# A change to a kernel

A Trainium2 kernel in raw Bass. Each change is traced through the code before it is run; then its result is given, and at the end why.

## The inputs

From the reference program:

~~~python
D_MODEL = 1024
BATCH = 1
SEQ = 1024
DEPTH = 2
ROPE_THETA = 10000.0
NORM_EPS = 1e-6
Q_BLOCK = 128
DIFF_HEADS = 4
DIFF_HEAD_DIM = 64
DIFF_QK_WIDTH = DIFF_HEADS * 2 * DIFF_HEAD_DIM
DIFF_WIDTH = DIFF_HEADS * 2 * DIFF_HEAD_DIM
DIFF_SUBLN_EPS = 1e-5
MLA_HEADS = 4
MLA_NOPE_DIM = 64
MLA_ROPE_DIM = 32
MLA_V_DIM = 64
MLA_Q_RANK = 256
MLA_KV_RANK = 128
MLA_WIDTH = MLA_HEADS * MLA_V_DIM
RET_HEADS = 4
RET_QK_DIM = 64
RET_V_DIM = 64
RET_CHUNK = 128
RET_QK_WIDTH = RET_HEADS * RET_QK_DIM
RET_WIDTH = RET_HEADS * RET_V_DIM
RET_GN_EPS = 1e-6
MIX_WIDTH = DIFF_WIDTH + MLA_WIDTH + RET_WIDTH
IN_SIZES = (DIFF_QK_WIDTH, DIFF_QK_WIDTH, DIFF_WIDTH,
            MLA_Q_RANK, MLA_KV_RANK, MLA_ROPE_DIM,
            RET_QK_WIDTH, RET_QK_WIDTH, RET_WIDTH, RET_WIDTH)
IN_COLS = sum(IN_SIZES)
FFN_HIDDEN = -(-8 * D_MODEL // (3 * 256)) * 256
kernel_name = "hybrid_diff_mla_retention_block"
_drawn_inputs = setup_inputs
def setup_inputs(seed: int = 0) -> dict:
    key = jax.random.key(seed)
    ks = jax.random.split(key, 24)
    f32 = jnp.float32
    L = DEPTH
    def dense(k, shape, fan_in):
        return jax.random.normal(k, shape, f32) * (fan_in ** -0.5)
    def gain(k, shape):
        return 1.0 + 0.01 * jax.random.normal(k, shape, f32)
    x = jax.random.normal(ks[0], (BATCH, SEQ, D_MODEL), f32)
    positions = (jnp.arange(SEQ, dtype=jnp.int32)[None, :]
                 + jax.random.randint(ks[1], (BATCH, 1), 0, 1024, dtype=jnp.int32))
    return {
        "x": x,
        "positions": positions,
        "attn_norm": gain(ks[2], (L, D_MODEL)),
        "w_in": dense(ks[3], (L, D_MODEL, IN_COLS), D_MODEL),
        "diff_lam_q1": 0.1 * jax.random.normal(ks[4], (L, DIFF_HEAD_DIM), f32),
        "diff_lam_k1": 0.1 * jax.random.normal(ks[5], (L, DIFF_HEAD_DIM), f32),
        "diff_lam_q2": 0.1 * jax.random.normal(ks[6], (L, DIFF_HEAD_DIM), f32),
        "diff_lam_k2": 0.1 * jax.random.normal(ks[7], (L, DIFF_HEAD_DIM), f32),
        "diff_subln": gain(ks[8], (L, 2 * DIFF_HEAD_DIM)),
        "mla_q_norm": gain(ks[9], (L, MLA_Q_RANK)),
        "mla_w_uq": dense(ks[10], (L, MLA_Q_RANK, MLA_HEADS * (MLA_NOPE_DIM + MLA_ROPE_DIM)), MLA_Q_RANK),
        "mla_kv_norm": gain(ks[11], (L, MLA_KV_RANK)),
        "mla_w_ukv": dense(ks[12], (L, MLA_KV_RANK, MLA_HEADS * (MLA_NOPE_DIM + MLA_V_DIM)), MLA_KV_RANK),
        "ret_gn_w": gain(ks[13], (L, RET_WIDTH)),
        "ret_gn_b": 0.01 * jax.random.normal(ks[14], (L, RET_WIDTH), f32),
        "w_out": dense(ks[15], (L, MIX_WIDTH, D_MODEL), MIX_WIDTH),
        "ffn_norm": gain(ks[16], (L, D_MODEL)),
        "w_gate": dense(ks[17], (L, D_MODEL, FFN_HIDDEN), D_MODEL),
        "w_up": dense(ks[18], (L, D_MODEL, FFN_HIDDEN), D_MODEL),
        "w_down": dense(ks[19], (L, FFN_HIDDEN, D_MODEL), FFN_HIDDEN),
        "final_norm": gain(ks[20], (D_MODEL,)),
    }
def setup_inputs(seed=0):
    import zlib
    import numpy as np
    out = dict(_drawn_inputs(seed))
    spreads = {}
    factors = {'attn_norm': 3.706,
     'diff_subln': 7.842,
     'mla_q_norm': 8.0,
     'mla_kv_norm': 8.0,
     'ret_gn_w': 8.0,
     'ret_gn_b': 8.0,
     'ffn_norm': 6.233,
     'final_norm': 5.914}
    for name, (base, spread) in spreads.items():
        noise = np.random.default_rng([zlib.crc32(name.encode()), seed]).standard_normal(out[name].shape)
        drawn = base * np.exp(spread * noise) if base else spread * noise
        out[name] = jnp.asarray(drawn.astype(out[name].dtype))
    for name, factor in factors.items():
        out[name] = (out[name] * factor).astype(out[name].dtype)
    return out
~~~

## The kernel

This version passes the check below. Parts that the changes do not touch are left out, as marked.

~~~python
import math
from contextlib import ExitStack
import numpy as np
import concourse.bass as bass
from concourse import mybir
F32 = mybir.dt.float32
F32R = mybir.dt.float32r
I32 = mybir.dt.int32
ALU = mybir.AluOpType
ACT = mybir.ActivationFunctionType
AX_X = mybir.AxisListType.X
P = 128
DEPTH = 2
SEQ = 1024
D = 1024
T = SEQ // P
KD = D // P
DESC = range(T - 1, -1, -1)
DIFF_HEADS, DIFF_DIM = 4, 64
MLA_HEADS, NOPE, ROPE, MLA_V = 4, 64, 32, 64
# ... lines 21 to 27 left out
KH = KD // 2
DIFF_W = DIFF_HEADS * 2 * DIFF_DIM
# ... lines 30 to 35 left out
MIX_RET = DIFF_W + MLA_HEADS * MLA_V
# ... lines 37 to 41 left out
Z_MLA, Z_RET, Z_UNITS = 4 * T, 5 * T, 7 * T
ROPE_RET = 4 * T
ATT_UNITS = DIFF_HEADS * T + MLA_HEADS * T
def groups_of_four(t):
# ... lines 46 to 52 stand in the diff
    return [u for u in (a + T - 1,) if 0 <= u < DIFF_HEADS * T]
def mla_roped(u):
    return 1 if u < 2 else 2 if u < 6 else 3
def mla_scaled(u):
    return u // 4 + 1
DIFF_STEPS = range(-T, DIFF_HEADS * T + 2)
def diff_rings():
    ring, after = 2 * KD, {}
    for a in DIFF_STEPS:
        if 0 <= a - 1 < DIFF_HEADS * T:
            ring += groups_of_four(T - 1 - (a - 1) % T)
        for u in diff_transposes(a):
            ring += 1
            after[u] = ring
    return after
# ... lines 68 to 74 stand in the diff
    inv_sum=ATT_UNITS, lam_ratio=DIFF_HEADS * T, p_ready=DIFF_HEADS * T, pv_done=ATT_UNITS, o_free=ATT_UNITS,
    o_sq=DIFF_HEADS * T, o_ms=3 * DIFF_HEADS * T, o_rr=DIFF_HEADS * T, o_out=ATT_UNITS,
    mix_out0=8 * ATT_UNITS, mix_out1=8 * ATT_UNITS,
    m_sq=T, m_sq2=T, m_ms=2, m_rstd=2, m_kab=2, m_krope=3, u_done=T, m_nope=T, m_vhi=T, m_qab=T, u_free=T,
# ... lines 79 to 131 left out
def hybrid_block_kernel(nc, x, positions, attn_norm, w_in, diff_lam_q1, diff_lam_k1, diff_lam_q2, diff_lam_k2,
# ... lines 133 to 141 left out
    KB = 1024
    HT, WSLOT, XREG, EREG, MREG, CREG = 0, 64 * KB, 128 * KB, 160 * KB, 176 * KB, 200 * KB
    def sb(name, shape, dt, at):
        return nc.alloc_sbuf_tensor_at(name, shape, dt, offset=base + at)
# ... lines 146 to 151 left out
    slots = [WSLOT, WSLOT + 32 * KB]
    w_diff = [weight(f"w_diff{i}", [P, KD, 3 * P], slots[i]) for i in range(2)]
    w_mla = weight("w_mla", [P, KD, MLA_COLS], slots[0])
    w_uq = weight("w_uq", [P, Q_RANK // P, MLA_HEADS * MLA_QK], slots[1])
    w_ukv = weight("w_ukv", [P, MLA_HEADS * (NOPE + MLA_V)], slots[1] + 8 * KB)
    w_ret = weight("w_ret", [P, KD, 4 * P], slots[0])
    w_o = [weight(f"w_o{i}", [P, KD, 512], slots[i]) for i in range(2)]
    fw = [{name: weight(f"fw{m}_{name}", [P, KH, P], (slots[0], XREG + 16 * KB)[m] + 4 * KB * i)
           for i, name in enumerate(("a11", "s2", "a12", "s3", "s1", "a22", "s4"))} for m in range(2)]
    fw_a21 = [sb(f"fw_a21_{m}", [P, KH, P], F32, slots[0] + (28 + 2 * m) * KB) for m in range(2)]
    X = sb("X", [P, T, D], F32, XREG)
# ... lines 163 to 169 left out
    mk_hi = sb("mk_hi", [MLA_QK, SEQ], F32R, XREG + 8 * KB)
    mk_lo = sb("mk_lo", [MLA_QK, SEQ], F32R, XREG + 12 * KB)
    m_v = sb("m_v", [P, T, MLA_HEADS, 2, MLA_V], F32R, XREG + 16 * KB)
    pt_hi = sb("pt_hi", [P, T, P], F32R, EREG)
# ... lines 174 to 181 stand in the diff
    d_mx = [sb(f"d_mx{i}", [P, P], F32, MREG + 22 * KB + 512 * i) for i in range(2)]
    d_sum = [sb(f"d_sum{i}", [P, P], F32, MREG + 20 * KB + 512 * i) for i in range(2)]
    m_sum = [sb(f"m_sum{i}", [P, MLA_V], F32, slots[1] + 8 * KB + 256 * i) for i in range(2)]
    square_out = sb("square_out", [P, P], F32, MREG + 17 * KB)
    m_q = sb("m_q", [P, T, MLA_HEADS, MLA_QK], F32, MREG)
    m_k = sb("m_k", [P, T, MLA_HEADS, MLA_QK], F32, MREG + 12 * KB)
    m_z = sb("m_z", [P, T, MLA_COLS], F32, slots[1] + 16 * KB)
    ct_hi = [sb(f"ct_hi{i}", [P, 3, P], F32R, slots[1] + (12, 29)[i] * KB) for i in range(2)]
    ct_lo = [sb(f"ct_lo{i}", [P, 3, P], F32R, slots[1] + (12, 29)[i] * KB + 1536) for i in range(2)]
    mk_a = sb("mk_a", [P, T, 2, 16], F32, EREG + 11 * KB)
    mk_b = sb("mk_b", [P, T, 2, 16], F32, EREG + 15 * KB)
    mq_a = sb("mq_a", [P, MLA_HEADS, 2, 16], F32, EREG + 5120)
    mq_b = sb("mq_b", [P, MLA_HEADS, 2, 16], F32, EREG + 5632)
    m_square = sb("m_square", [P, Q_RANK], F32, MREG + 21 * KB)
    decay = sb("decay", [P, RET_PAIRS, 2 * P], F32, EREG)
    gn_w = sb("gn_w", [P, RET_W], F32, EREG + 2 * KB)
    gn_b = sb("gn_b", [P, RET_W], F32, EREG + 3 * KB)
    rt_hi = [sb(f"rt_hi{i}", [P, 3, P], F32R, HT + 12 * KB + 1536 * i) for i in range(3)]
    rt_lo = [sb(f"rt_lo{i}", [P, 3, P], F32R, HT + 17 * KB + 1536 * i) for i in range(3)]
    rk_hi = [sb(f"rk_hi{i}", [P, P], F32R, EREG + 10 * KB + 512 * i) for i in range(2)]
    rk_lo = [sb(f"rk_lo{i}", [P, P], F32R, EREG + 11 * KB + 512 * i) for i in range(2)]
    rv = [sb(f"rv{i}", [P, 2, 2, RET_DIM], F32R, HT + (22 + i) * KB) for i in range(5)]
    r_z = [sb(f"r_z{n}", [P, 4 * P], F32, slots[1] + (16 + 2 * n) * KB if n < T else
# ... lines 205 to 227 left out
    low, high = slice(0, KH), slice(KH, KD)
# ... lines 229 to 268 left out
    ident = keep("ident", [P, P])
# ... lines 270 to 316 left out
    assert taken[0] <= 184, taken[0]
    assert base + at[0] <= nc.sbuf_usable_end, at[0] - CREG
# ... lines 319 to 321 left out
    with ctx:
        ctx.enter_context(nc.allow_non_contiguous_dma(reason="columns of gains and positions, a few KB"))
        banks = ctx.enter_context(nc.psum_tensor("banks", [P, 8, 512], F32))
        S = {name: ctx.enter_context(nc.semaphore(name)) for name in PER}
# ... lines 326 to 328 left out
        SCORE = [banks[:, 0:2, :].rearrange("p b n -> p (b n)"), banks[:, 2:4, :].rearrange("p b n -> p (b n)")]
        Z_BANK, O_BANK = 4, 7
        def z_bank(u):
            return O_BANK if u < T and u % 2 else Z_BANK
        TR_BANKS = (5, 6)
        NORM_BANKS = (4, 5, 6, 7)
        RET_INNER, RET_STATE, RET_OUT = (0, 1), 7, (2, 3)
        def tokens(t, n=1):
            return slice(t * P, (t + n) * P)
        def tile_of(unit):
            return T - 1 - unit % T
        DIFF_UNITS = DIFF_HEADS * T
        qk_ring = diff_rings()
        MLA_UNITS = MLA_HEADS * T
        MLA_STEPS = range(MLA_UNITS + 3)
        RET_UNITS = RET_PAIRS * T
        ret_unit_at = {(7 if n < T else 13) + n: n for n in range(RET_UNITS)}
        ROUND_RET = (0, 17)
        FINAL_POOL = 4
        NORM_TILES = (4, 5, 6, 7, 0, 1, 2, 3)
        def slot(chunk):
# ... lines 350 to 352 left out
        def _(sp):
            sp.dma_start(consts[:], const_dram).then_inc(S["const_in"], 16)
            sp.dma_start(ident[:], const_dram[:, C_IDENT:C_IDENT + P]).then_inc(S["const_in"], 16)
# ... lines 356 to 363 left out
            with sp.Fori(0, DEPTH) as L:
# ... lines 365 to 426 left out
                sp.wait_ge(S["pv_done"], L * PER["pv_done"] + ATT_UNITS)
# ... lines 428 to 435 left out
                sp.sem_inc(S["passed"], 1)
                sp.wait_ge(S["tr_done"], L * PER["tr_done"] + RING - 2 * 2 * KD - RET_UNITS + T + 2)
                load_out(1)
                sp.wait_ge(S["x_saved"], L * PER["x_saved"] + 16)
                sp.sem_inc(S["passed"], 1)
                for half in range(2):
                    sp.wait_ge(S["tr_done"], L * PER["tr_done"] + RING - NORM2_RINGS - 2 * KD + (half + 1) * KD)
# ... lines 443 to 462 left out
                sp.sem_inc(S["passed"], 1)
                sp.wait_ge(S["tr_done"], L * PER["tr_done"] + RING)
# ... lines 465 to 531 left out
        def _(pe):
# ... lines 533 to 535 left out
            def products(bank, pairs, first=True, last=True, resumes=False):
                mm = None
                for i, (lhsT, rhs) in enumerate(pairs):
                    mm = pe.matmul(bank, lhsT, rhs, start=first and i == 0, stop=last and i == len(pairs) - 1,
# ... lines 540 to 543 left out
            with pe.Fori(0, DEPTH) as L:
                ring, freed = [0], [0]
# ... lines 546 to 549 left out
                def take_ring(n_banks=2):
                    r = ring[0]
                    if r - n_banks + 1 > freed[0]:
                        pe.wait_ge(S["tr_free"], L * PER["tr_free"] + r - n_banks + 1)
                    ring[0] += 1
                    return banks[:, (TR_BANKS if n_banks == 2 else NORM_BANKS)[r % n_banks], :]
# ... lines 556 to 562 left out
                def project(u, t, chunk, w, n, parts=(0, 1)):
# ... lines 564 to 571 left out
                    for part in parts:
                        pairs = [pair for k in range(part * KD // 2, (part + 1) * KD // 2) for pair in
                                 split((ht_hi[:, k, tokens(t)], ht_lo[:, k, tokens(t)]), (w[0][:, k, :], w[1][:, k, :]))]
                        mm = products(bank, pairs, first=part == 0, last=part == 1)
# ... lines 576 to 585 left out
                def diff_transpose(u):
# ... lines 587 to 590 left out
                    tr.then_inc(S["tr_done"], 1)
                    assert qk_ring[u] == ring[0]
                def diff_scores(a):
                    t = tile_of(a)
                    if a % T == 0:
                        pe.wait_ge(S["tr_free"], L * PER["tr_free"] + qk_ring[a + T - 1])
                    for m in range(2):
# ... lines 598 to 600 left out
                        for c in range(0, (t + 1) * P, 512):
# ... lines 602 to 604 left out
                            mm = products(SCORE[m][:, c:c + n], [(dq_hi[:, m, tokens(t)], keys), (dq_lo[:, m, tokens(t)], keys)],
                                          last=not diagonal)
                        mm = pe.matmul(SCORE[m][:, tokens(t)], ident_r[:], mask_r[:], start=False, stop=True)
                        mm.then_inc(S["s_done"], 1)
                def weighted(bank, hi, lo, v, width):
                    for kb, v_kb in enumerate(v):
                        pe.matmul(bank[:, 0:2 * width], hi[:, kb, :], v_kb.rearrange("p c d -> p (c d)"), start=kb == 0, stop=False)
                        mm = pe.matmul(bank[:, 0:width], lo[:, kb, :], v_kb[:, 0, :], start=False, stop=kb == len(v) - 1)
                    mm.then_inc(S["pv_done"], 1)
                def transpose_probs(tile, t):
                    for b in range(0, t + 1, 4):
# ... lines 616 to 618 left out
                        tr.then_inc(S["tr_done"], 1)
# ... lines 620 to 625 left out
                def diff_output(a):
# ... lines 627 to 629 left out
                    if a >= 1:
                        pe.wait_ge(S["o_free"], L * PER["o_free"] + a)
                    if p_ring[a] > freed[0]:
                        pe.wait_ge(S["tr_free"], L * PER["tr_free"] + p_ring[a])
# ... lines 634 to 636 left out
                def mla_transpose_latents(u):
# ... lines 638 to 641 left out
                    tr.then_inc(S["tr_done"], 1)
                    ct_ring[u] = ring[0]
                ct_ring = {}
                def mla_up(u):
# ... lines 646 to 650 left out
                    if u == 0:
                        pe.wait_ge(S["s_exp"], L * PER["s_exp"] + 2 * DIFF_HEADS * T)
                    pe.wait_ge(S["tr_free"], L * PER["tr_free"] + ct_ring[u])
# ... lines 654 to 679 left out
                def mla_transpose(u):
# ... lines 681 to 687 left out
                    pe.transpose(bank[0:MLA_QK, P:2 * P], m_k[:, T - 1 - t, h, :], ident[:]).then_inc(S["tr_done"], 1)
                    mqk_ring[u] = ring[0]
                mqk_ring, mp_ring = {}, {}
                def mla_scores(a):
                    t = tile_of(a)
                    j = 2 * DIFF_UNITS + a
                    if a % T == 0:
                        pe.wait_ge(S["tr_free"], L * PER["tr_free"] + mqk_ring[a + T - 1])
# ... lines 696 to 703 left out
                def mla_probs(a):
                    if 0 <= a < MLA_UNITS:
                        pe.wait_ge(S["s_exp"], L * PER["s_exp"] + 2 * DIFF_UNITS + a + 1)
                        transpose_probs(mexpo[a % 2], tile_of(a))
                        mp_ring[a] = ring[0]
                def mla_output(a):
                    if not 0 <= a < MLA_UNITS:
                        return
                    h, t = a // T, tile_of(a)
                    pe.wait_ge(S["o_free"], L * PER["o_free"] + DIFF_UNITS + a)
# ... lines 714 to 720 stand in the diff
                    if u < T + 2:
                        mla_up(u - 2)
                    if u >= 4:
                        mla_transpose(u - 4)
# ... lines 725 to 730 left out
                for a in MLA_STEPS:
                    if a < MLA_UNITS and a % T:
                        mla_scores(a)
                    ret_project(a, 0)
                    mla_probs(a - 1)
                    ret_project(a, 1)
# ... lines 737 to 742 stand in the diff
                    n = p * T + t
                    pe.wait_ge(S["r_xz"], L * PER["r_xz"] + n + 1)
                    bank = take_ring()
                    pe.transpose(bank[:, tokens(0)], r_rot[n][:, 0:2, :].rearrange("p a d -> p (a d)"), ident[:])
                    pe.transpose(bank[:, tokens(1)], r_rot[n][:, 2:4, :].rearrange("p a d -> p (a d)"), ident[:])
                    pe.transpose(bank[:, tokens(2)], r_xzt[n % 3][:, 0:2, :].rearrange("p a d -> p (a d)"), ident[:])\
                        .then_inc(S["tr_done"], 1)
                    ret_ready[n] = ring[0]
                ret_ready = {}
                def ret_inner(p, t):
                    n = p * T + t
                    pe.wait_ge(S["tr_free"], L * PER["tr_free"] + ret_ready[n])
# ... lines 755 to 757 left out
                    for j in range(2):
                        at_ = slice(64 * j, 64 * j + 64)
                        mm = products(banks[:, RET_INNER[j], 0:P], split((hi[at_, 1, :], lo[at_, 1, :]), (hi[at_, 0, :], lo[at_, 0, :])))
                    mm.then_inc(S["ri_done"], 1)
# ... lines 762 to 770 left out
                def ret_output(p, t):
# ... lines 772 to 780 left out
                    for j in range(2):
# ... lines 782 to 785 left out
                        for i, (hi, lo, sides) in enumerate(operands):
                            pe.matmul(banks[:, RET_OUT[j], 0:P].rearrange("p (c d) -> p c d", c=2), hi, sides, start=i == 0, stop=False)
                            mm = pe.matmul(banks[:, RET_OUT[j], 0:64], lo, sides[:, 0, :], start=False, stop=i == len(operands) - 1)
                    mm.then_inc(S["ro_done"], 1)
                pe.wait_ge(S["s_exp"], L * PER["s_exp"] + PER["s_exp"])
                pe.wait_ge(S["o_free"], L * PER["o_free"] + PER["o_free"])
# ... lines 792 to 817 left out
                def transpose_last_tile():
                    pe.wait_ge(S["n_xn"], L * PER["n_xn"] + 2 * T)
                    for c in range(2):
# ... lines 821 to 823 left out
                        tr.then_inc(S["tr_done"], 1)
                    assert ring[0] == RING
                def gate_up(g, has_before):
                    for m in range(2):
                        order = gu_order(not has_before and m == 0)
                        for i, p in enumerate(order):
# ... lines 830 to 851 left out
                            if not has_before and m == 1 and p == 1:
                                pe.wait_ge(S["tr_free"], L * PER["tr_free"] + RING - 1)
# ... lines 854 to 862 left out
                for i in range(DN_STEPS):
# ... lines 864 to 876 left out
                    for j in range(4):
                        mm = products(banks[:, (4 if p in (6, 7, 4) else 0) + j, :],
# ... lines 879 to 882 left out
        def _(act):
# ... lines 884 to 890 left out
            with act.Fori(0, DEPTH) as L:
                ring = [0]
# ... lines 893 to 971 left out
                def diff_exponentials(a):
                    if 0 <= a < DIFF_UNITS:
                        for m in range(2):
                            if a >= 2:
                                act.wait_ge(S["pv_done"], L * PER["pv_done"] + a - 1)
# ... lines 977 to 985 left out
                def mla_high(u):
# ... lines 987 to 989 left out
                    act.activation(ct_hi[u % 2][:].rearrange("p b n -> p (b n)"), banks[:, TR_BANKS[r % 2], 0:3 * P], ACT.Copy).then_inc(S["tr_hi"], 1)
                def mla_up(u):
                    t = tile_of(u)
                    act.wait_ge(S["u_done"], L * PER["u_done"] + u + 1)
                    if u == 5:
                        act.wait_ge(S["mix_out0"], L * PER["mix_out0"] + 16 * DIFF_HEADS * T // 2)
                        act.wait_ge(S["mix_out1"], L * PER["mix_out1"] + 16 * DIFF_HEADS * T // 2)
                    qb = banks[:, 2 * (u % 2), 0:MLA_HEADS * MLA_QK].rearrange("p (h d) -> p h d", h=MLA_HEADS)
                    kvb = banks[:, 2 * (u % 2) + 1, :].rearrange("p (h d) -> p h d", h=MLA_HEADS)
                    act.activation(m_v[:, t, :, 0, :], kvb[:, :, NOPE:], ACT.Copy).then_inc(S["m_vhi"], 1)
# ... lines 1000 to 1028 left out
                def mla_qk(u):
# ... lines 1030 to 1033 left out
                    act.activation(mk_hi[:, tokens(t)], bank[:, P:2 * P], ACT.Copy).then_inc(S["tr_hi"], 1)
# ... lines 1035 to 1050 left out
                def ret_scaled(n):
                    act.wait_ge(S["rope_sum"], L * PER["rope_sum"] + ROPE_RET + n + 1)
                    if n >= 3:
                        act.wait_ge(S["tr_done"], L * PER["tr_done"] + ret_ring + n - 2)
# ... lines 1055 to 1069 left out
                def ret_high(n):
# ... lines 1071 to 1073 left out
                    act.activation(rt_hi[n % 3][:].rearrange("p b n -> p (b n)"), banks[:, TR_BANKS[r % 2], 0:3 * P], ACT.Copy)\
                        .then_inc(S["tr_hi"], 1)
# ... lines 1076 to 1084 left out
                for a in MLA_STEPS:
                    if 0 <= a - 1 < MLA_UNITS:
                        high_probs(DIFF_UNITS + a - 1, tile_of(a - 1), mpt_hi[(a - 1) % 2], 1)
                    if 0 <= a < MLA_UNITS:
                        exponentials(2 * DIFF_UNITS + a, mexpo[a % 2][:, 0:(tile_of(a) + 1) * P], a, 0, tile_of(a))
                    if a in ret_unit_at:
# ... lines 1091 to 1096 stand in the diff
                        if 0 <= a - ROUND_RET[p] < PARTS:
                            weights(CH_RET + p, [a - ROUND_RET[p]])
                    if a > MLA_UNITS:
                        n = a - MLA_UNITS - 1
# ... lines 1101 to 1124 left out
                def evict_rows(dst, blocks, n=512):
                    for k in blocks:
                        r = round_ring()
                        st = act.activation(dst[:, k % KH, 0:n], banks[:, NORM_BANKS[r % 4], 0:n], ACT.Copy, scale=ffn_gain[:, k:k + 1])
                        st.then_inc(S["tr_free"], 1)
# ... lines 1130 to 1132 left out
                for t in range(T):
                    square_rows(1, t, t, "out_add", T + t + 1)
                    if t == T - 3:
                        act.wait_ge(S["x_kept0"], L * PER["x_kept0"] + PER["x_kept0"])
                        evict_rows(f11, range(KH))
                        act.wait_ge(S["tr_free"], L * PER["tr_free"] + RING - NORM2_RINGS + KH)
                        h_high(1, f11[:])
                    if t == T - 2:
                        evict_rows(f21, range(KH, KD))
                        act.wait_ge(S["tr_free"], L * PER["tr_free"] + RING - NORM2_RINGS + 2 * KH)
                        h_high(2, f21[:])
                def evict_last_tile():
# ... lines 1145 to 1153 left out
                    act.wait_ge(S["tr_free"], L * PER["tr_free"] + RING - 1)
# ... lines 1155 to 1234 left out
        def _(dve):
            dve.sem_inc(S["x_done"], X_CREDIT)
            dve.sem_inc(S["db_sum"], SUM_CREDIT)
# ... lines 1238 to 1250 left out
            table_step(dve.tensor_scalar(turns[:], ang[:], 1.0 / (2 * math.pi), magic, ALU.mult, ALU.add))
            table_step(dve.tensor_scalar(turns[:], turns[:], magic, None, ALU.subtract))
            left = 2 * math.pi
            for bits in (5, 13, 30, 50):
                part = round(left * 2.0 ** bits) / 2.0 ** bits
                left -= part
                table_step(dve.scalar_tensor_tensor(red[:], turns[:], -part, ang[:] if bits == 5 else red[:], ALU.mult, ALU.add))
            top = float(np.nextafter(np.float32(math.pi), np.float32(0)))
            table_step(dve.tensor_scalar(red[:], red[:], top, -top, ALU.min, ALU.max))
            table_step(dve.scalar_tensor_tensor(cosarg[:], red[:], -1.0, red[:], ALU.mult, ALU.max))
# ... lines 1261 to 1270 stand in the diff
                        dve.wait_ge(S["n_rstd"], L * PER["n_rstd"] + roots)
                        dve.tensor_scalar(halves[t // 4][:, t % 4, :], X[:, t, :], row_rstd[:, t:t + 1], None, ALU.mult)\
                            .then_inc(S["n_xn"], 1)
                def low_rows(half, gain, blocks=range(KD)):
                    for k in blocks:
# ... lines 1276 to 1279 left out
                        if gain is None:
                            lo = dve.tensor_tensor(ht_lo[:, k, at_], bank, hi, ALU.subtract)
                        else:
                            lo = dve.scalar_tensor_tensor(ht_lo[:, k, at_], bank, gain[:, k:k + 1], hi, ALU.mult, ALU.subtract)
                        lo.then_inc(S["tr_free"], 1)
# ... lines 1285 to 1288 left out
                low_rows(1, attn_gain, range(4, KD))
                low_rows(0, attn_gain)
                for m in range(2):
                    if m:
                        dve.wait_ge(S["lam"], L * PER["lam"] + 1)
                    dve.tensor_tensor_reduce(lam_prod[:], lam_vec[:, 2 * m, :], lam_vec[:, 2 * m + 1, :], 1.0, 0.0, ALU.mult,
                                             ALU.add, lam_sum[:, m:m + 1]).then_inc(S["lam"], 1)
                dve.wait_ge(S["lam"], L * PER["lam"] + 3)
                dve.tensor_tensor(neg_lam[:], lam_exp[:, 1:2], lam_exp[:, 0:1], ALU.subtract).then_inc(S["lam"], 1)
                dve.wait_ge(S["lam"], L * PER["lam"] + 4)
                dve.tensor_tensor(neg_lam[:], neg_lam[:], lam_const[:, 0:1], ALU.subtract)
                dve.tensor_scalar(subln[:], subln[:], lam_const[:, 1:2], None, ALU.mult).then_inc(S["lam"], 1)
                dve.wait_ge(S["lam"], L * PER["lam"] + 5)
# ... lines 1302 to 1317 left out
                def diff_low(u):
# ... lines 1319 to 1324 left out
                    dve.tensor_tensor(low, bank[64:P, 1], low.bitcast(F32), ALU.subtract).then_inc(S["tr_free"], 1)
# ... lines 1326 to 1344 left out
                def low_probs(t, hi=pt_hi, lo=pt_lo):
                    for b in range(0, t + 1, 4):
                        r = low_ring()
                        n = min(4, t + 1 - b)
                        dve.tensor_tensor(lo[:, b:b + n, :], banks[:, TR_BANKS[r % 2], 0:n * P].rearrange("p (b n) -> p b n", n=P),
                                          hi[:, b:b + n, :].bitcast(F32), ALU.subtract).then_inc(S["tr_free"], 1)
                def diff_take(a):
                    if 0 <= a < DIFF_UNITS:
                        dve.wait_ge(S["pv_done"], L * PER["pv_done"] + a + 1)
# ... lines 1354 to 1356 left out
                def take_output(dst, bank, width):
                    dve.tensor_reduce(dst, bank[:, 0:2 * width].rearrange("p (c d) -> p d c", c=2), AX_X, ALU.add).then_inc(S["o_free"], 1)
# ... lines 1359 to 1373 left out
                def mla_low_latents(u):
                    r = low_ring()
                    dve.tensor_tensor(ct_lo[u % 2][:].rearrange("p b n -> p (b n)"), banks[:, TR_BANKS[r % 2], 0:3 * P],
                                      ct_hi[u % 2][:].rearrange("p b n -> p (b n)").bitcast(F32), ALU.subtract).then_inc(S["tr_free"], 1)
# ... lines 1378 to 1397 left out
                def mla_up(u):
                    t = tile_of(u)
                    dve.wait_ge(S["m_nope"], L * PER["m_nope"] + u + 1)
                    qb = banks[:, 2 * (u % 2), 0:MLA_HEADS * MLA_QK].rearrange("p (h d) -> p h d", h=MLA_HEADS)
                    kvb = banks[:, 2 * (u % 2) + 1, :].rearrange("p (h d) -> p h d", h=MLA_HEADS)
# ... lines 1403 to 1405 left out
                    dve.tensor_tensor(mq_a[:], qr, cos_m[:, t, :].unsqueeze(1).unsqueeze(1).to_broadcast([P, MLA_HEADS, 2, 16]), ALU.mult)
                    dve.tensor_tensor(mq_b[:], qr[:, :, ::-1, :], sin_m[:, t].unsqueeze(1).to_broadcast([P, MLA_HEADS, 2, 16]),
                                      ALU.mult).then_inc(S["m_qab"], 1)
                    dve.tensor_tensor(m_v[:, t, :, 1, :], kvb[:, :, NOPE:], m_v[:, t, :, 0, :].bitcast(F32), ALU.subtract).then_inc(S["u_free"], 1)
                def mla_low(u):
                    t = tile_of(u)
                    r = low_ring()
                    bank = banks[0:MLA_QK, TR_BANKS[r % 2], :]
                    dve.scalar_tensor_tensor(mq_lo[:, tokens(t)], bank[:, 0:P], MLA_SCALE, mq_hi[:, tokens(t)].bitcast(F32),
                                             ALU.mult, ALU.subtract)
                    dve.tensor_tensor(mk_lo[:, tokens(t)], bank[:, P:2 * P], mk_hi[:, tokens(t)].bitcast(F32), ALU.subtract)\
                        .then_inc(S["tr_free"], 1)
                def mla_sum(a):
                    if 0 <= a < MLA_UNITS:
                        dve.wait_ge(S["s_exp"], L * PER["s_exp"] + 2 * DIFF_UNITS + a + 1)
                        if a >= 4:
                            dve.wait_ge(S["o_out"], L * PER["o_out"] + DIFF_UNITS + a - 3)
                        dve.reciprocal(inv_sum[:, a % 4, 0:1], exp_sum[:, a % 2, 0:1]).then_inc(S["inv_sum"], 1)
# ... lines 1424 to 1431 stand in the diff
                    if u <= T:
                        mla_low_latents(u - 1)
                    if u < T + 2:
                        mla_up(u - 2)
# ... lines 1436 to 1448 left out
                def ret_low(n):
                    r = low_ring()
                    dve.tensor_tensor(rt_lo[n % 3][:].rearrange("p b n -> p (b n)"), banks[:, TR_BANKS[r % 2], 0:3 * P],
                                      rt_hi[n % 3][:].rearrange("p b n -> p (b n)").bitcast(F32), ALU.subtract).then_inc(S["tr_free"], 1)
# ... lines 1453 to 1471 left out
                def ret_moments(n):
# ... lines 1473 to 1476 left out
                    dve.tensor_reduce(r_sum[b][:], banks[:, RET_OUT[0]:RET_OUT[1] + 1, 0:P].rearrange("p j (c d) -> p j d c", c=2),
                                      AX_X, ALU.add).then_inc(S["r_take"], 1)
# ... lines 1479 to 1483 left out
                    dve.sem_inc(S["passed"], 1)
# ... lines 1485 to 1496 left out
                for a in MLA_STEPS:
                    mla_take(a - 3)
                    if a < MLA_UNITS and a % T:
                        negated_max(2 * DIFF_UNITS + a, a, 0, tile_of(a))
                    if 0 <= a - 1 < MLA_UNITS:
# ... lines 1502 to 1507 stand in the diff
                    if a - 1 in ret_unit_at:
                        ret_rotate(ret_unit_at[a - 1])
                    if a > MLA_UNITS:
                        ret_low_v(a - MLA_UNITS - 1)
# ... lines 1512 to 1522 left out
                def gu_sums(m, g, has_before):
# ... lines 1524 to 1528 left out
                    dve.tensor_tensor(s1, fw_a21[m][:], a22, ALU.add).then_inc(S["f_sum"], 1)
# ... lines 1530 to 1540 left out
                for q in range(2 * T):
# ... lines 1542 to 1546 left out
                    dve.tensor_tensor(X[:, t, cols], X[:, t, cols], banks[:, q % 4, :], ALU.add).then_inc(S["out_add"], 1)
# ... lines 1548 to 1563 left out
                def sums_of_halves():
                    dve.wait_ge(S["tr_free"], L * PER["tr_free"] + RING - 2 - KH)
                    h_sum(1, t1, f12, f11, early)
                    dve.wait_ge(S["tr_free"], L * PER["tr_free"] + RING - 2)
                    dve.wait_ge(S["tr_done"], L * PER["tr_done"] + RING)
# ... lines 1569 to 1572 left out
                    st.then_inc(S["tr_free"], 1)
                    dve.wait_ge(S["h_f32"], L * PER["h_f32"] + 1)
                    h_sum(3, t1, f12, f11, late)
                    dve.wait_ge(S["tr_free"], L * PER["tr_free"] + RING - 1)
# ... lines 1577 to 1594 left out
                def gate_up(g, has_before, has_next):
                    for m in range(2):
# ... lines 1597 to 1604 left out
                        dve.tensor_tensor(u2[m][:], u1[m][:], b[1], ALU.add).then_inc(S["u_s2"], 1)
# ... lines 1606 to 1611 left out
                        dve.tensor_tensor(u3[m][:], u1[m][:], b[1], ALU.add).then_inc(S["u_s3"], 1)
# ... lines 1613 to 1620 left out
                        dve.tensor_tensor(u1[m][:], u3[m][:], b[2], ALU.add).then_inc(S["u_u1"], 1)
# ... lines 1622 to 1708 left out
        def _(pool):
# ... lines 1710 to 1713 left out
            with pool.Fori(0, DEPTH) as L:
                def inverse_roots(norm, groups, done):
                    squared = norm * T
                    for i, (start, end) in enumerate(groups):
                        cols = slice(start, end)
                        squared += end - start
                        if norm:
                            pool.wait_ge(S["n_xn"], L * PER["n_xn"] + T)
                        pool.wait_ge(S["n_sq"], L * PER["n_sq"] + squared)
                        pool.sem_inc(S["passed"], 1)
                        pool.tensor_scalar(row_ms[:, cols], row_ss[:, cols], 1.0 / D, NORM_EPS, ALU.mult, ALU.add).then_inc(S["n_ms"], 1)
                        pool.wait_ge(S["n_ms"], L * PER["n_ms"] + done + i + 1)
                        inverse_root(row_rstd[:, cols], row_ms[:, cols]).then_inc(S["n_rstd"], 1)
# ... lines 1727 to 1747 left out
                def diff_rotation(u):
                    if not 0 <= u < DIFF_UNITS:
                        return
                    if u >= 2:
                        pool.wait_ge(S["tr_done"], L * PER["tr_done"] + qk_ring[u - 2])
                    rotation(u, rope_a[u % 2], rope_b[u % 2], qk_rot[u % 2], 2).then_inc(S["rope_sum"], 1)
                def diff_root(a):
# ... lines 1755 to 1758 left out
                    pool.sem_inc(S["passed"], 1)
                    pool.tensor_scalar(o_ms[:, b], o_ss[:, b], 1.0 / (2 * DIFF_DIM), SUBLN_EPS, ALU.mult, ALU.add).then_inc(S["o_ms"], 1)
# ... lines 1761 to 1770 left out
                def mla_roots(half):
                    units = slice(4 * half, 4 * half + 4)
                    pool.wait_ge(S["m_sq"], L * PER["m_sq"] + 4 * half + 4)
                    pool.sem_inc(S["passed"], 1)
                    pool.tensor_scalar(m_msq[:, 0, units], m_ss[:, 0, units], 1.0 / Q_RANK, NORM_EPS, ALU.mult, ALU.add)
                    pool.tensor_scalar(m_msq[:, 1, units], m_ss[:, 1, units], 1.0 / KV_RANK, NORM_EPS, ALU.mult, ALU.add).then_inc(S["m_ms"], 1)
# ... lines 1777 to 1779 left out
                def mla_k_rotation(units, kab):
# ... lines 1781 to 1783 left out
                    pool.tensor_tensor(m_k[:, units, :, NOPE:], a, b, ALU.add).then_inc(S["m_krope"], 1)
                def mla_q_rotation(t):
                    u = T - 1 - t
                    pool.wait_ge(S["m_qab"], L * PER["m_qab"] + u + 1)
                    pool.tensor_tensor(m_q[:, t, :, NOPE:], mq_a[:].rearrange("p h s d -> p h (s d)"), mq_b[:].rearrange("p h s d -> p h (s d)"),
                                       ALU.add).then_inc(S["m_qrope"], 1)
                for a in DIFF_STEPS:
# ... lines 1791 to 1802 left out
                    elif a == (CH_UKV - 2) * T + 1:
                        pool.wait_ge(S["w_in1"], L * PER["w_in1"] + 16 * 10)
                        pool.sem_inc(S["passed"], 1)
# ... lines 1806 to 1810 left out
                pool.wait_ge(S["pv_done"], L * PER["pv_done"] + DIFF_UNITS)
# ... lines 1812 to 1814 left out
                pool.wait_ge(S["mix_out0"], L * PER["mix_out0"] + 16 * DIFF_HEADS * T // 2)
                pool.wait_ge(S["mix_out1"], L * PER["mix_out1"] + 16 * DIFF_HEADS * T // 2)
                mla_k_rotation(slice(6, T), 2)
                for u in range(3, T):
                    mla_q_rotation(tile_of(u))
                for step in range(MLA_UNITS + 3):
                    a = step - 3
# ... lines 1822 to 1828 stand in the diff
                        n = ret_unit_at[step - 1]
                        pool.wait_ge(S["rope_ab"], L * PER["rope_ab"] + ROPE_RET + n + 1)
                        pool.tensor_tensor(r_rot[n], r_ab[0][:].rearrange("p v s d -> p v (s d)"),
                                           r_ab[1][:].rearrange("p v s d -> p v (s d)"), ALU.add).then_inc(S["rope_sum"], 1)
# ... lines 1833 to 1850 left out
                def ret_root(n):
                    b = n % 2
                    pool.wait_ge(S["r_mv"], L * PER["r_mv"] + n + 1)
                    pool.sem_inc(S["passed"], 1)
                    pool.tensor_scalar(r_ms[:, b, :], mv[:, b, :, 1], GN_EPS, None, ALU.add).then_inc(S["r_ms"], 1)
                    pool.wait_ge(S["r_ms"], L * PER["r_ms"] + n + 1)
                    inverse_root(r_rs[:, b, :], r_ms[:, b, :]).then_inc(S["r_rstd"], 1)
                def ret_finish(n):
# ... lines 1859 to 1865 left out
                    pool.tensor_tensor(r_mx[b][:], r_mx[b][:], gn_b[:, cols], ALU.add).then_inc(S["r_gb"], 1)
# ... lines 1867 to 1894 left out
                def add_down(p):
# ... lines 1896 to 1898 left out
                    for j in range(4):
                        pool.wait_ge(S[taken], L * PER[taken] + j + 1)
                        if p == 6:
                            pool.tensor_tensor(X[:, j, 512:D], X[:, j, 512:D], d_s2[:, j, :], ALU.add).then_inc(S["d_x12"], 1)
                        else:
                            for cols in (slice(0, 512), slice(512, D)):
                                pool.tensor_tensor(X[:, 4 + j, cols], X[:, 4 + j, cols], d_s1[:, j, :], ALU.add).then_inc(S["d_x2"], 1)
# ... lines 1906 to 1908 left out
            for i, t in enumerate(NORM_TILES):
                col = slice(t, t + 1)
                pool.wait_ge(S["f_sq"], i + 1)
                pool.tensor_scalar(row_ms[:, col], row_ss[:, col], 1.0 / D, NORM_EPS, ALU.mult, ALU.add).then_inc(S["f_ms"], 1)
# ... lines 1913 to 1940 left out
~~~

## The check

Each version is built for the chip and then run in the instruction-level simulator with its race detector on. The run must end, and the outputs must be finite and agree with the reference within bounds. A version can fail by a data race, a semaphore race, a deadlock, NaN or inf, wrong values, a read of memory that it has not written, or a refusal by the build. The simulator fills memory that was never written with NaN and refuses most reads of bytes that still belong to an earlier tile. The race detector takes semaphore waits and drains, with what follows from them, as order. Queue order serves between TensorE's matmuls and transposes, except in the row-tile case below; on another engine it does not order a compute instruction's write after an earlier compute instruction's read, whatever the distance. It also counts as data races, when nothing orders them, two engines on one PSUM bank and 32-partition quadrant, reads included; two matmuls from different row tiles of one tiling mode into one bank and quadrant; and two Pool instructions in which different Q7 cores both read or both write the same 16 partitions, the cores being counted from each operand's start partition. A wait on an engine's compute instruction covers its earlier compute instructions. Most reads of SBUF or PSUM bytes last written under another tensor's name are refused, padding included.

## Change 1, to the kernel above

~~~diff
--- before.py
+++ after.py
@@ -46,7 +46,7 @@
     return (t + 4) // 4
 PT_RINGS = sum(groups_of_four(t) for t in range(T))
 NORM2_RINGS = 2 * KD + 2
-RING = 2 * KD + 4 * (T + PT_RINGS) + (T + 4 * (T + PT_RINGS)) + 2 * T + 2 * KD + NORM2_RINGS
+RING = 2 * KD + 4 * (T + PT_RINGS) + (T + 4 * (2 * T + PT_RINGS)) + 2 * T + 2 * KD + NORM2_RINGS
 PARTS = 4
 V_SLOTS = T + 2
 def diff_transposes(a):
@@ -68,7 +68,7 @@
 PER = dict(
     params_in=16 * 8, ret_in=16 * 3, x_saved=16, x_back0=16, x_back1=16, mix_in=16,
     w_in0=16 * (3 + 3 + 1 + 4 + 4 + 1), w_in1=16 * (3 + 3 + 4 + 1), w_gain=1, w_hi=PARTS * CHUNKS, w_lo=CHUNKS,
-    lam=5, n_sq=2 * T, n_ms=5, n_rstd=5, n_xn=2 * T, tr_done=RING, tr_hi=RING - NORM2_RINGS, tr_free=RING - 1,
+    lam=5, n_sq=2 * T, n_ms=5, n_rstd=5, n_xn=2 * T, tr_done=RING, tr_hi=RING - NORM2_RINGS - MLA_HEADS * T, m_back=MLA_HEADS * T, tr_free=RING - 1,
     z_done=Z_UNITS, z_free=Z_UNITS, rope_ab=6 * T, rope_sum=6 * T, v_hi=6 * T,
     s_done=2 * DIFF_HEADS * T + MLA_HEADS * T, s_max=2 * DIFF_HEADS * T + MLA_HEADS * T,
     s_exp=2 * DIFF_HEADS * T + MLA_HEADS * T,
@@ -174,8 +174,9 @@
     pt_lo = sb("pt_lo", [P, T, P], F32R, EREG + 4 * KB)
     expo = [sb("expo0", [P, 2, SEQ], F32, EREG + 8 * KB), sb("expo1", [P, 2, SEQ], F32, MREG)]
     mexpo = [sb(f"mexpo{i}", [P, SEQ], F32, EREG + (8 + 4 * i) * KB) for i in range(2)]
-    mpt_hi = [pt_hi, sb("mpt_hi1", [P, T, P], F32R, slots[1])]
-    mpt_lo = [pt_lo, sb("mpt_lo1", [P, T, P], F32R, slots[1] + 4 * KB)]
+    mpt = [sb(f"mpt{i}", [P, T, 2, P], F32R, (EREG, slots[1])[i]) for i in range(2)]
+    mpt_hi, mpt_lo = ([x[:, :, c, :] for x in mpt] for c in range(2))
+    m_out = [sb(f"m_out{i}", [P, P], F32, slots[1] + 10 * KB + 512 + 512 * i) for i in range(2)]
     rope_a = [sb(f"rope_a{i}", [P, 4, 2, 32], F32, MREG + (8 + i) * KB) for i in range(2)]
     rope_b = [sb(f"rope_b{i}", [P, 4, 2, 32], F32, MREG + (10 + i) * KB) for i in range(2)]
     qk_rot = [sb(f"qk_rot{i}", [P, 4, 2, 64], F32, MREG + (12 + 2 * i) * KB) for i in range(2)]
@@ -714,7 +715,15 @@
                     if mp_ring[a] > freed[0]:
                         pe.wait_ge(S["tr_free"], L * PER["tr_free"] + mp_ring[a])
                         freed[0] = mp_ring[a]
-                    weighted(banks[:, O_BANK, :], mpt_hi[a % 2], mpt_lo[a % 2], [m_v[:, kb, h] for kb in range(t + 1)], MLA_V)
+                    for kb in range(t + 1):
+                        mm = pe.matmul(banks[:, O_BANK, 0:2 * P], m_v[:, kb, h].rearrange("p c d -> p (c d)"),
+                                       mpt[a % 2][:, kb].rearrange("p c n -> p (c n)"), start=kb == 0, stop=kb == t)
+                    mm.then_inc(S["pv_done"], 1)
+                def mla_back(a):
+                    if 0 <= a < MLA_UNITS:
+                        pe.wait_ge(S["o_free"], L * PER["o_free"] + DIFF_UNITS + a + 1)
+                        bank = take_ring()
+                        pe.transpose(bank[:, 0:P], m_out[a % 2][:], ident[:]).then_inc(S["tr_done"], 1)
                 for u in range(3, T + 4):
                     if u <= T:
                         mla_transpose_latents(u - 1)
@@ -737,6 +746,7 @@
                     mla_output(a - 2)
                     if a < MLA_UNITS and a % T == 0:
                         mla_scores(a)
+                    mla_back(a - 3)
                     if a + T < MLA_UNITS:
                         mla_transpose(a + T)
                 def ret_transpose(p, t):
@@ -1091,6 +1101,8 @@
                         n = ret_unit_at[a]
                         act.wait_ge(S["z_done"], L * PER["z_done"] + Z_RET + n + 1)
                         act.activation(r_z[n][:], banks[:, Z_BANK, :], ACT.Copy).then_inc(S["z_free"], 1)
+                    if 0 <= a - 3 < MLA_UNITS:
+                        ring[0] += 1
                     if a + T < MLA_UNITS:
                         mla_qk(a + T)
                     for p in range(RET_PAIRS):
@@ -1261,10 +1273,11 @@
             table_step(dve.tensor_scalar(cosarg[:], cosarg[:], -1.0, math.pi / 2, ALU.mult, ALU.add))
             dve.wait_ge(S["tab_act"], 1)
             with dve.Fori(0, DEPTH) as L:
-                ring = [0]
+                ring, high = [0], [0]
                 def low_ring():
                     ring[0] += 1
-                    dve.wait_ge(S["tr_hi"], L * PER["tr_hi"] + ring[0])
+                    high[0] += 1
+                    dve.wait_ge(S["tr_hi"], L * PER["tr_hi"] + high[0])
                     return ring[0] - 1
                 def scale_rows(tiles, roots, halves=(rows, rows1)):
                     for t in tiles:
@@ -1424,8 +1437,17 @@
                 def mla_take(a):
                     if 0 <= a < MLA_UNITS:
                         dve.wait_ge(S["pv_done"], L * PER["pv_done"] + DIFF_UNITS + a + 1)
+                        if a >= 2:
+                            dve.wait_ge(S["m_back"], L * PER["m_back"] + a - 1)
+                        take_output(m_out[a % 2][:], banks[:, O_BANK, :], P)
+                def mla_back(a):
+                    if 0 <= a < MLA_UNITS:
+                        ring[0] += 1
+                        dve.wait_ge(S["tr_done"], L * PER["tr_done"] + ring[0])
                         dve.wait_ge(S["o_out"], L * PER["o_out"] + DIFF_UNITS + a - 1)
-                        take_output(m_sum[a % 2][:], banks[:, O_BANK, :], MLA_V)
+                        dve.tensor_reduce(m_sum[a % 2][:], banks[:, TR_BANKS[(ring[0] - 1) % 2], 0:P].rearrange("p (c d) -> p d c", c=2), AX_X, ALU.add)\
+                            .then_inc(S["m_back"], 1)
+                        dve.sem_inc(S["tr_free"], 1)
                 mla_up(0)
                 mla_latents(1)
                 for u in range(3, T + 4):
@@ -1502,6 +1524,7 @@
                         low_probs(tile_of(a - 1), mpt_hi[(a - 1) % 2], mpt_lo[(a - 1) % 2])
                     if a < MLA_UNITS and a % T == 0:
                         negated_max(2 * DIFF_UNITS + a, a, 0, tile_of(a))
+                    mla_back(a - 3)
                     if a + T < MLA_UNITS:
                         mla_low(a + T)
                     mla_sum(a - 1)
@@ -1822,7 +1845,7 @@
                     if a >= 0:
                         pool.wait_ge(S["inv_sum"], L * PER["inv_sum"] + DIFF_UNITS + a + 1)
                         pool.wait_ge(S[f"mix_out{a % 2}"], L * PER[f"mix_out{a % 2}"] + 16 * ((DIFF_UNITS + a) // 2))
-                        pool.wait_ge(S["o_free"], L * PER["o_free"] + DIFF_UNITS + a + 1)
+                        pool.wait_ge(S["m_back"], L * PER["m_back"] + a + 1)
                         pool.tensor_tensor(m_mx[a % 2][:], m_sum[a % 2][:], inv_sum[:, a % 4, 0:1].to_broadcast([P, MLA_V]), ALU.mult)\
                             .then_inc(S["o_out"], 1)
                     if step - 1 in ret_unit_at:
~~~

### Trace

1. The hunks, in order.
- `RING` grows by 4·T = 32 transposition rings per layer.
- `PER`: `tr_hi` leaves those 32 out, and `m_back=32` is new.
- SBUF: `mpt[i]` is `[P,T,2,P]` at EREG and slots[1], with `mpt_hi`/`mpt_lo` as its views. `m_out` is two 512-byte tiles at slots[1]+10.5 KB.
- PE `mla_output`: V becomes stationary and 256 probability columns move into bank 7. PE `mla_back(a-3)` transposes `m_out` into bank 5 or 6.
- ACT skips one ring per `mla_back`.
- DVE: `high` counts `tr_hi` apart from `ring`. `mla_take` writes `m_out`. `mla_back` reduces the transposed bank into `m_sum`, then runs `dve.sem_inc(S["tr_free"], 1)`.
- Pool waits `m_back` instead of `o_free`.

2. Ring totals. MLA used T + 4(T + PT_RINGS) rings, and 32 returns make it T + 4(2T + PT_RINGS), the new constant. `MLA_STEPS` is range(35), so `mla_back(a-3)` runs for a = 3..34, which is units 0..31. DVE and ACT have the same bounds. `tr_hi` loses the 32 that ACT does not increment. Balanced.

3. Ring order at step a. PE: probs(a-1), back(a-3), transpose(a+T). ACT: `high_probs`, `ring[0] += 1`, `mla_qk`. DVE: `low_probs`, `mla_back`, `mla_low`. At a = 3 and a = 20 the three agree. At a = 34 only the return is left. The bank `TR_BANKS[(ring[0]-1)%2]` on DVE equals PE's `r % 2`.

4. Arithmetic. lhsT is `[keys, (c d)]`, 128 columns; the moving operand is `[keys, (c n)]`, 256 columns. The output `[128, 256]` takes 1 KiB of bank 7, within a bank. `take_output(..., P)` sums the hi and lo probabilities, giving `[(c d), tokens]`. The transpose gives `[tokens, (c d)]`, and the reduce over c gives `[P, 64]`, the shape of `m_sum`. The sum now also has the lo·lo term, which is harmless. Each VectorE reduce has one PSUM input and writes fp32 to SBUF, so the operands are legal.

5. Space. `mpt[i]` is 8·2·128·4 = 8192 bytes, exactly the former hi plus lo pair. `m_sum` ends at slots[1]+8.5 KB, `m_out` spans 10.5 to 11.5 KB, and `ct_hi[0]` starts at 12 KB. `w_ukv` may cover 8 to 12 KB, but its PE readers are earlier in PE order than the `pv_done` on which `mla_take` waits. Where `m_mx` lies is left out. `m_out` is written whole before its transpose, and `mpt[:, kb]` is written in both halves for every kb ≤ t by ACT and `low_probs`. Whether `high_probs` takes a strided view is in left-out lines.

6. Is `m_out[a%2]` overwritten while PE reads it? `mla_take(2)` waits `m_back` ≥ 1. That increment belongs to the reduce of unit 0, which waited on `tr_done` for PE's transpose of unit 0. For a = 31 the wait is 30, unit 29. This closes. `m_sum[a%2]` is guarded by `o_out` ≥ DIFF_UNITS + a - 1, so unit a-2 has been read by Pool.

7. Deadlock? At step a, PE's back(a-3) needs `mla_take(a-3)`, first in DVE's step, which needs `pv_done` of unit a-3 from PE step a-1. DVE's `mla_back(a-3)` needs that PE transpose and `o_out` of unit a-5, whose `m_back` came at DVE step a-2. No cycle appears. `mla_output(a-2)` waits `o_free` for unit a-3, the same first instruction.

8. What frees the return bank? The lines are `dve.tensor_reduce(m_sum..., banks[...TR_BANKS...])` with `.then_inc(S["m_back"], 1)`, then `dve.sem_inc(S["tr_free"], 1)`. Every other printed freeing of a ring bank is attached to the reading instruction. Here the completion increment goes to `m_back`, which only DVE and Pool wait on in the printed lines. The Trainium skill, on PSUM, says a sequencer-only instruction waits only for earlier ones to be dispatched, so an increment on a trailing one is not a completion signal.

9. Numbers. Let the return at step a = 9 take ring r. `mla_transpose(17)` takes r+1. At step 10 `mla_probs(9)` takes r+2, the same bank as r. `take_ring` waits `tr_free` ≥ r+1, whose last unit is the detached increment. Does another wait order PE behind the reduce? `mla_probs(9)` waits `s_exp` of unit 9; its `negated_max` at DVE step 9 stands before `mla_back(6)`, since 9 % T ≠ 0. `ret_project` and the rest of `mla_scores` are partly left out, but scores of unit 10 need nothing that DVE makes after the reduce by any printed line. `m_back` is not awaited on PE. So PE may write bank 5 or 6 while VectorE reads it, all four quadrants, and no completion orders them.

10. Does the count also mix sources? Ring r+1 waits `tr_free` ≥ r, meant to be the last `low_probs` increment. The detached increment comes after the wait for `tr_done` of ring r, but PE's ring r waited only for r-1. If `low_probs` of ring r-1 is still running when the sequencer increments, the value r is met by the wrong increment. This is a possible semaphore race of the same origin. If the builder gives `sem_inc` engine completion semantics, both concerns vanish, since a wait on an engine's compute instruction covers its earlier compute instructions. The printed uses of `sem_inc`, such as `S["passed"]` after waits and the starting credits, never show it publishing a finished read.

11. Remaining places. Pool reads `m_sum` after `m_back` ≥ a+1, attached to its writer: sound. Bank 7 is rewritten only after `o_free`, attached to the `m_out` reduce. At EREG, ACT and DVE now write bytes that the other engine wrote as `pt_lo`/`pt_hi`. PE's read of them is covered by `pv_done` if `high_probs` waits on it, in left-out lines.

12. Weighing. Counts, shapes, space and wait cycles hold. The weak point is the detached `tr_free` increment: the forecast is a PSUM conflict between the VectorE reduce and a later TensorE transpose, ahead of the related semaphore race. The doubt is how the increment is modelled. Were it to pass, this same read would be the riskiest access, closed only by that increment counting as completion.

Verdict before the run: it fails with a data race (chance of passing: 40 in 100).

### Result

The version failed with a semaphore race.

~~~text
SemaphoreRace: DVE (I-14465) increments semaphore 119:tr_free from 121 to 122 and is not ordered after PE (I-4717)'s wait for it >= 121, which can be met by DVE (I-14457) (incremented it to 121) and also by this update: on hardware the wait may pass after either.
~~~

## Trying a fix

Step 10 found it. By the printed ring order, I-14457 is likely unit 2's last `low_probs` subtraction (121), I-14465 unit 0's detached `sem_inc` (122). The repair must publish `tr_free` only after the reduce completes, which also closes step 9's bank conflict.

~~~diff
--- before.py
+++ after.py
@@ -1448,4 +1448,5 @@
                         dve.tensor_reduce(m_sum[a % 2][:], banks[:, TR_BANKS[(ring[0] - 1) % 2], 0:P].rearrange("p (c d) -> p d c", c=2), AX_X, ALU.add)\
                             .then_inc(S["m_back"], 1)
+                        dve.wait_ge(S["m_back"], L * PER["m_back"] + a + 1)
                         dve.sem_inc(S["tr_free"], 1)
                 mla_up(0)
~~~

The reduce of unit a raises `m_back` to a + 1, and a wait on it covers the earlier subtraction, so 122 follows both 121 and the PSUM read. No count or byte changes. DVE waits only for its own finished work, so no cycle is added. The remaining risk is a fault that this one hid, such as left-out waits around the interleaved `mpt` bytes or the place of `m_mx` beside `m_out`. Chance of passing: 75 in 100.

The patched version passed the check.

The run confirms that the race is gone and that no second fault hid behind it in the simulator; the patched version was not run on a chip. The patch cures the fault. It gives up DVE's freedom to start `mla_low` before the return's reduce ends. Another place would be the reduce itself: attach `tr_free` there, wait for it, and then raise `m_back` bare. That was not run.

## Why change 1 failed

The rule that decides is the detector's: an increment that a wait did not count is safe when it is ordered after the wait, or after the increments that the wait counted. The bare increment was ordered after neither.

Before the change, the printed increments of `tr_free` in the MLA loop were attached to VectorE's own reads of the ring banks, so none could come ahead of an earlier subtraction.

The Trainium skill's PSUM page supports the rule: a sequencer-only increment may fire while engine work is in flight. A chip would be exposed too, as PE could write a bank that VectorE still reads; not run.

The trace in hindsight. Step 10 held the reported fault: "the value r is met by the wrong increment". Its indices are right, and r = 121 is the first case. Step 12 went wrong by ranking it below the bank conflict, without asking which is met first.

Printed code answers that: at step 3, `mla_transpose(11)` asks for 121. The conflict of step 9 needs `mla_probs(3)` a step later, waiting for 122.

Step 10 also left open that `sem_inc` might count as completion, and called the race only possible. The detector needs no such schedule to occur, only a wait that an unordered increment can also meet, and the wait for `tr_done` of at least 122 proves nothing about the subtraction that raises `tr_free` to 121.

Step 9's conflict is a second hazard by the skill's rule and the printed waits, though the run did not report it and some waits are left out. The patched version does not have it, since its increment waits until the reduce has completed.

To carry over. When a counted semaphore gains a bare `sem_inc` among increments attached to engine instructions, check whether the previous attached increment is known complete; if not, a wait for its value that both increments can meet is a semaphore race, unless the bare increment is ordered after that wait. Here the race is met before the conflict on the bank that the bare increment frees.
